# A change to a kernel

A Trainium2 kernel in Tile. Each change is traced through the code before it is run; then its result is given, and at the end why.

## The inputs

From the reference program:

~~~python
D_MODEL = 1024
BATCH = 1
SEQ = 512
DEPTH = 2
CTX_LEN = 256
GRID_W = 64
N_MIXERS = 4
D_FF = 4 * D_MODEL
NORM_EPS = 1e-6
ROPE_THETA = 10000.0
CONV_W = 4
CONV_PAD = (2, 1)
CHUNK = 64
GDN_QK_HEADS = 8
GDN_V_HEADS = 16
GDN_HEAD_DIM = 128
GDN_KEY_DIM = GDN_QK_HEADS * GDN_HEAD_DIM
GDN_VALUE_DIM = GDN_V_HEADS * GDN_HEAD_DIM
GDN_CONV_DIM = 2 * GDN_KEY_DIM + GDN_VALUE_DIM
GDN_IN_DIM = GDN_CONV_DIM + GDN_VALUE_DIM + 4 * GDN_V_HEADS
RET_HEADS = 4
RET_DK = 256
RET_DV = 512
RET_KEY_DIM = RET_HEADS * RET_DK
RET_VALUE_DIM = RET_HEADS * RET_DV
RET_IN_DIM = 2 * RET_KEY_DIM + 2 * RET_VALUE_DIM
LRU_WIDTH = 1280
LRU_BLOCKS = 10
LRU_BLOCK_W = LRU_WIDTH // LRU_BLOCKS
LRU_C = 8.0
SWA_Q_HEADS = 16
SWA_KV_HEADS = 4
SWA_GROUP = SWA_Q_HEADS // SWA_KV_HEADS
SWA_HEAD_DIM = 64
SWA_WINDOW = 128
SWA_BLOCK = 128
SWA_Q_DIM = SWA_Q_HEADS * SWA_HEAD_DIM
SWA_KV_DIM = SWA_KV_HEADS * SWA_HEAD_DIM
SWA_IN_DIM = SWA_Q_DIM + 2 * SWA_KV_DIM
~~~

The reference program's inputs, by name, type and shape:

~~~text
x: float32 [1, 512, 1024]
c: float32 [1, 1024]
ctx: float32 [1, 256, 1024]
c_ctx: float32 [1024]
norm_mix_g: float32 [2, 1024]
norm_ffn_g: float32 [2, 1024]
w_mod: float32 [2, 1024, 6144]
b_mod: float32 [2, 6144]
w_ff1: float32 [2, 1024, 4096]
w_ff2: float32 [2, 4096, 1024]
norm_out_g: float32 [1024]
gdn_w_in: float32 [1, 1024, 6208]
gdn_conv_w: float32 [1, 4, 4096]
gdn_a_log: float32 [1, 2, 16]
gdn_dt_bias: float32 [1, 2, 16]
gdn_norm_g: float32 [1, 128]
gdn_w_out: float32 [1, 2048, 1024]
ret_w_in: float32 [1, 1024, 6144]
ret_decay_logit: float32 [1, 2, 4]
ret_norm_g: float32 [1, 2048]
ret_w_out: float32 [1, 2048, 1024]
lru_w_in: float32 [0, 1024, 2560]
lru_conv_w: float32 [0, 4, 1280]
lru_conv_b: float32 [0, 1280]
lru_w_gate: float32 [0, 2, 10, 128, 256]
lru_b_gate: float32 [0, 2, 10, 256]
lru_lambda: float32 [0, 2, 1280]
lru_w_out: float32 [0, 1280, 1024]
swa_w_in: float32 [0, 1024, 1536]
swa_sink: float32 [0, 16]
swa_w_out: float32 [0, 1024, 1024]
~~~

## The kernel

This version passes the check below. Parts that the changes do not touch are left out, as marked.

~~~python
import math
import itertools
from contextlib import ExitStack
import concourse.bass as bass
import concourse.tile as tile
from concourse import mybir
from concourse.masks import make_identity
from concourse._compat import with_exitstack
F32 = mybir.dt.float32
F32R = mybir.dt.float32r
AF = mybir.ActivationFunctionType
ALU = mybir.AluOpType
PSUM = bass.MemoryType.PSUM
DRAM = bass.MemoryType.DRAM
D = 1024
NC_T = 256
NL_T = 512
T = NC_T + NL_T
NT = T // 128
DFF = 4096
EPS = 1e-6
NCH = 6
CH = 128
NEG = -1.0e30
YD = 1
PRI = 300
PS = 250
P2 = 400
ZN = (6,)
GATE = 6
SC0 = (3, 4)
RG = 2
WP = 200
ORDER0 = ((0,), (1,), (2, 3), (4, 5))
GROUPS = [(0, 1), (3, 4), (2, 5)]
class Trunk:
    def __init__(self, ctx, tc, ins, out, dbg):
        self.ctx, self.tc, self.nc = ctx, tc, tc.nc
        self.i, self.out, self.dbg = ins, out, dbg or {}
    def pool(self, es, name, bufs=1, **kw):
        if kw.get("space") is not DRAM:
            kw.setdefault("reuse_waits", "tile")
        return es.enter_context(self.tc.tile_pool(name=name, bufs=bufs, **kw))
    def split(self, hi, lo, src, scale=None):
        nc = self.nc
        if scale is None:
            nc.scalar.activation(out=hi, in_=src, func=AF.Copy)
            nc.vector.tensor_tensor(out=lo, in0=src, in1=hi.bitcast(F32), op=ALU.subtract)
        else:
            nc.scalar.activation(out=hi, in_=src, func=AF.Copy, scale=scale)
            nc.vector.scalar_tensor_tensor(
                out=lo, in0=src, scalar=scale, in1=hi.bitcast(F32), op0=ALU.mult, op1=ALU.subtract
            )
    def w_cols(self, src, parts=2):
        n = 8 // parts
        res = []
        for h in range(parts):
            raw = self.wraw.tile([128, n, 128], F32, tag="raw", name="raw")
# ... lines 59 to 63 left out
            hl = self.whl.tile([128, 2, n, 128], F32R, tag="hl", name="hl")
# ... lines 65 to 67 left out
    def w_block(self, w, row, col):
        raw = self.wraw.tile([128, 2, 512], F32, tag="raw", name="raw")
        self.nc.sync.dma_start(
            out=raw, in_=w[row:row + 256, col:col + 512].rearrange("(k p) f -> p k f", p=128))
        hl = self.whl.tile([128, 2, 2, 512], F32R, tag="hl", name="hl")
        self.split(hl[:, 0], hl[:, 1], raw)
        return hl
    def gemm_t(self, ps, w, xt, t0, n):
        nc = self.nc
        for k in range(8):
            for i, (a, b) in enumerate(((0, 0), (0, 1), (1, 0))):
                nc.tensor.matmul(
                    ps, lhsT=w(a, k), rhs=xt[:, b, k, t0:t0 + n],
                    start=(k == 0 and i == 0), stop=(k == 7 and i == 2))
    def setup(self):
        nc, ctx = self.nc, self.ctx
        self.const = self.pool(ctx, "const")
        self.dram = self.pool(ctx, "dram", space=DRAM)
        self.ident = self.const.tile([128, 128], F32, name="ident")
        make_identity(nc, self.ident)
        self.ones = self.const.tile([128, 2], F32, name="ones")
        nc.vector.memset(self.ones, 1.0)
        self.mhalf = self.const.tile([128, 1], F32, name="mhalf")
        nc.vector.memset(self.mhalf, -0.5)
        self.onr = self.const.tile([128, 128], F32R, name="onr")
        nc.vector.tensor_copy(self.onr, self.ones[:, 0:1].to_broadcast([128, 128]))
        self.cst = self.const.tile([128, 16], F32, name="cst")
        self.modd = self.dram.tile([2, 2, 6 * D], F32, name="modd")
        self.xd = [self.dram.tile([T, D], F32, name=f"xd{n}") for n in range(2)]
        self.strips = self.dram.tile([4, 128, 896 + 640], F32, name="strips")
        self.xt = self.const.tile([128, 2, 8, T], F32R, name="xt")
    def rsq(self, out, in_):
        self.nc.gpsimd.tensor_tensor(
            out=out, in0=in_, in1=self.mhalf[:in_.shape[0]].to_broadcast(list(in_.shape)), op=ALU.pow
        )
    def mod_start(self, mp, pps, tag):
        nc = self.nc
        crow = mp.tile([16, 128], F32, name="crow")
        nc.sync.dma_start(out=crow[0:8], in_=self.i["c"].rearrange("o (k p) -> (o k) p", p=128))
        nc.sync.dma_start(out=crow[8:16], in_=self.i["c_ctx"].rearrange("(k p) -> k p", p=128))
        cs = mp.tile([40, 128], F32, name="cs")
# ... lines 109 to 111 left out
        ps = pps.tile([128, 40], F32, tag=tag, name="cps")
        nc.tensor.transpose(ps, cs, self.ident[:40, :40])
        nc.vector.tensor_copy(self.cst, ps[:, 0:16])
        col = mp.tile([128, 3, 8], F32, name="col")
# ... lines 116 to 118 left out
    def mod_cols(self, mp, pps, tags, col, xr):
        nc = self.nc
        vec = mp.tile([128, 2, 8, 2], F32, name="vec")
        for q in range(4):
            for ch in (1, 0):
                raw = mp.tile([128, 8, 256], F32, tag="mraw", name="mraw", bufs=4)
                c0 = ch * D + q * 256
                nc.sync.dma_start(
                    out=raw, in_=self.i["w_mod"][0, :, c0:c0 + 256].rearrange("(k p) f -> p k f", p=128))
                pr = pps.tile([2, 256], F32, tag=tags[ch], name="mps")
                for k in range(8):
                    nc.tensor.matmul(pr, lhsT=self.cst[:, k:16:8], rhs=raw[:, k], start=(k == 0), stop=(k == 7))
                row = mp.tile([2, 256], F32, tag="mrow", name="mrow", bufs=2)
                nc.scalar.activation(out=row, in_=pr, func=AF.Copy)
                ps = pps.tile([128, 2, 2], F32, tag="pp", name="mtps")
                for j in range(2):
                    nc.tensor.transpose(ps[:, j], row[:, j * 128:(j + 1) * 128], self.ident[0:2, 0:2])
                for j in range(2):
                    k = 2 * q + j
                    if ch:
                        nc.vector.tensor_scalar(
                            out=vec[:, 1, k], in0=ps[:, j], scalar1=col[:, 1, k:k + 1], scalar2=col[:, 2, k:k + 1],
                            op0=ALU.add, op1=ALU.mult)
                    else:
                        nc.vector.tensor_scalar(
                            out=vec[:, 0, k], in0=ps[:, j], scalar1=col[:, 0, k:k + 1], scalar2=None, op0=ALU.add)
                yield
            if q:
                self.mod_apply(vec, q - 1, xr)
        self.mod_apply(vec, 3, xr)
    def mod_apply(self, vec, q, xr):
        nc = self.nc
        for k in (2 * q, 2 * q + 1):
            hi, lo = self.xt[:, 0, k], xr[:, k]
            for v, t0, n in ((0, NC_T, NL_T), (1, 0, NC_T)):
                sh, sc = vec[:, 0, k, v:v + 1], vec[:, 1, k, v:v + 1]
                nc.scalar.activation(
                    out=hi[:, t0:t0 + n], in_=lo[:, t0:t0 + n], func=AF.Identity, scale=sc, bias=sh)
                nc.vector.tensor_scalar(
                    out=lo[:, t0:t0 + n], in0=lo[:, t0:t0 + n], scalar1=sc, scalar2=sh,
                    op0=ALU.mult, op1=ALU.add)
            nc.vector.tensor_tensor(
                out=self.xt[:, 1, k], in0=lo, in1=hi.bitcast(F32), op=ALU.subtract)
    def mod_part(self, mp, pps, ptag, l, ch, n, n_v, nk, eng=None, rb=1):
        nc = self.nc
        eng = eng or nc.vector
        col = ch * D + n * 256
        accs = [mp.tile([128, 256], F32, tag=f"ma{v}", name=f"ma{v}") for v in range(n_v)]
        for f in range(8 // nk):
            raw = mp.tile([128, nk, 256], F32, tag="mraw", name="mraw", bufs=rb)
            nc.sync.dma_start(
                out=raw,
                in_=self.i["w_mod"][l, f * nk * 128:(f + 1) * nk * 128, col:col + 256].rearrange(
                    "(k p) f -> p k f", p=128))
            for k in range(nk):
                for v in range(n_v):
                    c = self.cst[:, v * 8 + f * nk + k:v * 8 + f * nk + k + 1]
                    if f == 0 and k == 0:
                        eng.tensor_scalar(
                            out=accs[v], in0=raw[:, k], scalar1=c, scalar2=None, op0=ALU.mult)
                    else:
                        eng.scalar_tensor_tensor(
                            out=accs[v], in0=raw[:, k], scalar=c, in1=accs[v], op0=ALU.mult, op1=ALU.add)
        yield
        hls = []
        for v in range(n_v):
            hl = mp.tile([128, 2, 256], F32R, tag=f"mhl{v}", name="mhl")
            with self.after("ACT", "DVE"):
                self.split(hl[:, 0], hl[:, 1], accs[v])
            hls.append(hl)
        yield
        for v in range(n_v):
            hl = hls[v]
            ps = pps.tile([128, 256], F32, tag=ptag, name="mps2")
            with self.after("PE"):
                for a in range(2):
                    nc.tensor.matmul(ps, lhsT=self.onr, rhs=hl[:, a], start=(a == 0), stop=(a == 1))
            m = mp.tile([128, 256], F32, tag=f"ma{v}", name="mb")[0:1]
            nc.sync.dma_start(out=m, in_=self.i["b_mod"][l:l + 1, col:col + 256])
            nc.vector.tensor_tensor(out=m, in0=ps[0:1], in1=m, op=ALU.add)
            nc.sync.dma_start(out=self.modd[l, v:v + 1, col:col + 256], in_=m)
    def mod_rows(self, mp, pps, ptag, l, ch, n):
        nc = self.nc
        col = ch * D + n * 128
        m = mp.tile([2, 128], F32, tag="mrow", name="mrow")
        nc.sync.dma_start(out=m, in_=self.i["b_mod"][l:l + 1, col:col + 128].partition_broadcast(2))
        raw = mp.tile([128, 8, 128], F32, tag="mraw", name="mraw")
        nc.sync.dma_start(out=raw, in_=self.i["w_mod"][l, :, col:col + 128].rearrange("(k p) f -> p k f", p=128))
        yield
        ps = pps.tile([128, 128], F32, tag=ptag, name="mps2")
        with self.after("PE"):
            for k in range(8):
                g = 32 * (k % 4)
                nc.tensor.matmul(
                    ps[g:g + 2], lhsT=self.cst[:, k:k + 9:8], rhs=raw[:, k],
                    start=(k < 4), stop=(k >= 4), tile_position=(0, g))
        for g in range(4):
            nc.vector.tensor_tensor(out=m, in0=ps[32 * g:32 * g + 2], in1=m, op=ALU.add)
        nc.sync.dma_start(out=self.modd[l, :, col:col + 128], in_=m)
    def bcast(self, pool, tag, ap, bufs=None):
        t = pool.tile([128, D], F32, tag=tag, name=tag, **({"bufs": bufs} if bufs else {}))
        self.nc.sync.dma_start(out=t, in_=ap.partition_broadcast(128))
        return t
    def norm_vecs(self, pool, l, g, sh, sc, n_v):
        nc = self.nc
        gb = self.bcast(pool, "gb", g)
        res = []
        for v in range(n_v):
            a = self.bcast(pool, f"nsc{v}", self.modd[l, v, sc * D:(sc + 1) * D])
            nc.vector.scalar_tensor_tensor(out=a, in0=a, scalar=1.0, in1=gb, op0=ALU.add, op1=ALU.mult)
            b = pool.tile([128, 8], F32, tag=f"nsh{v}", name="nsh")
            nc.sync.dma_start(out=b, in_=self.modd[l, v, sh * D:(sh + 1) * D].rearrange("(k p) -> p k", p=128))
            res.append((a, b))
        return res
    def norm_stat(self, pool, x):
        nc = self.nc
        junk = pool.tile([128, D], F32, tag="njunk", name="njunk")
        ms = pool.tile([128, 1], F32, tag="nms", name="nms", bufs=4)
        nc.scalar.activation(out=junk, in_=x, func=AF.Square, accum_out=ms)
        r = pool.tile([128, 1], F32, tag="nr", name="nr", bufs=4)
        nc.vector.tensor_scalar(out=r, in0=ms, scalar1=1.0 / D, scalar2=EPS, op0=ALU.mult, op1=ALU.add)
        self.rsq(r, r)
        return r, junk
    def norm_t(self, pool, pps, ptag, x, vec, t0, r=None):
        nc, xt = self.nc, self.xt
        if r is None:
            r, xn = self.norm_stat(pool, x)
        else:
            xn = pool.tile([128, D], F32, tag="njunk", name="njunk")
        nc.vector.scalar_tensor_tensor(out=xn, in0=x, scalar=r, in1=vec[0], op0=ALU.mult, op1=ALU.mult)
        for half in range(2):
            ps = pps.tile([128, 4, 128], F32, tag=ptag, name="nps")
            for k in range(4):
                nc.tensor.transpose(ps[:, k, :], xn[:, (half * 4 + k) * 128:(half * 4 + k + 1) * 128], self.ident)
            for k in range(4):
                b = vec[1][:, half * 4 + k:half * 4 + k + 1]
                hi, lo = (xt[:, n, half * 4 + k, t0:t0 + 128] for n in range(2))
                nc.scalar.activation(out=hi, in_=ps[:, k], func=AF.Identity, bias=b)
                nc.vector.scalar_tensor_tensor(
                    out=lo, in0=ps[:, k], scalar=b, in1=hi.bitcast(F32), op0=ALU.add, op1=ALU.subtract)
    def src_x(self, t):
        if t < 2:
            return self.i["ctx"][0, t * 128:(t + 1) * 128, :]
        return self.i["x"][0, (t - 2) * 128:(t - 1) * 128, :]
    def layer0_mix(self):
        nc = self.nc
        es_a = ExitStack()
        es_b = ExitStack()
        self.psg = self.pool(es_a, "psg", space=PSUM)
        self.gc = ("gl", 2)
        psk = self.pool(es_a, "psk", space=PSUM)
        self.wraw = self.pool(es_a, "wraw0", bufs=2)
        self.whl = self.pool(es_a, "whl0", bufs=3)
        keep = self.pool(es_a, "keep")
        with ExitStack() as es:
            npool = self.pool(es, "n0", bufs=2)
            mpool = self.pool(es, "m0")
            wpool = self.pool(es, "m1")
            col = self.mod_start(mpool, psk, "kk0")
            raw = mpool.tile([128, 8, T], F32, name="xraw")
            def x_tile(t):
                x = npool.tile([128, D], F32, tag="x0", name="x0", bufs=3)
                nc.sync.dma_start(out=x, in_=self.src_x(t))
                r, xn = self.norm_stat(npool, x)
                nc.vector.tensor_scalar(out=xn, in0=x, scalar1=r, scalar2=None, op0=ALU.mult)
                for half in range(2):
                    ps = psk.tile([128, 4, 128], F32, tag=("uo0", "uo1")[half], name="nps")
                    for k in range(4):
                        nc.tensor.transpose(ps[:, k, :], xn[:, (half * 4 + k) * 128:(half * 4 + k + 1) * 128], self.ident)
                    dst = raw[:, half * 4:half * 4 + 4, t * 128:(t + 1) * 128]
                    if half:
                        nc.scalar.activation(out=dst, in_=ps, func=AF.Copy)
                    else:
                        nc.vector.tensor_copy(dst, ps)
            mods = self.mod_cols(wpool, psk, ("kk0", "kk1"), col, raw)
            for ts in ORDER0:
                next(mods)
                for t in ts:
                    x_tile(t)
            for _ in mods:
                pass
        self.gdn_globals(keep, psk)
        self.gdn_buffers(keep)
        scan = self.pool(es_a, "scan")
        prep = self.pool(es_b, "prep")
        self.yd = self.dram.tile([16, 128, T], F32, name="yd")
        self.zd = self.dram.tile([16, 128, T], F32, name="zd")
        zs = iter(range(16))
        def fill_z():
            h = next(zs, None)
            if h is not None:
                self.z_tile(h, prep)
        st = [{} for _ in range(8)]
        self.mark = {}
        free = ("kk0", "kk1", "uo0", "uo1")
        s1 = [self.gdn_s1(p, st[p], psk, scan, prep) for p in range(8)]
        sv = [self.gdn_sv(p, st[p], prep) for p in range(8)]
        s2 = [self.gdn_s2(p, st[p], psk, scan, prep, free if p == 0 else ("pp",)) for p in range(8)]
        hi = lambda: self.tc.high_priority(PRI)
        for _ in s1[0]:
            pass
        self.gdn_bt(0, st[0], prep)
        n = 0
        while True:
            with hi():
                if next(s2[0], 0) == 0:
                    for _ in self.gdn_iv(0, st[0], psk, prep, free):
                        pass
                    self.gdn_kn(0, st[0], psk, scan)
                    self.gdn_kn(1, st[0], psk, scan)
                    self.gdn_bt(1, st[1], prep)
                    break
            if n == 0:
                fill_z()
            if n in (5, 6):
                next(sv[0])
            elif 7 <= n < 10:
                next(s1[1], None)
            elif n >= 12 and n % 2 == 0 and n < 26:
                fill_z()
            n += 1
        es_l = ExitStack()
        mods = [
            self.mod_rows(prep, psk, "pp", 0, ch, q) for ch in (2, 3, 4) for q in range(8)]
        mods = itertools.chain(*mods)
        ys = []
        for p in range(8):
            g1 = s1[p + 2] if p < 6 else iter(())
            gv = sv[p + 1] if p < 7 else iter(())
            g2 = s2[p + 1] if p < 7 else iter(())
            for n in range(12):
                with hi():
                    self.gdn_step(p, n // 2, n % 2, st[p], psk, scan)
                with self.tc.high_priority(P2):
                    if n == 1:
                        self.gdn_kn(2, st[p], psk, scan)
                    while ys and ys[0][0] <= 12 * p + n:
                        _, q, k = ys.pop(0)
                        self.gdn_y2(q, k, st[q], psk, self.mark["DVE"])
                    for k, last in enumerate((1, 4, 5)):
                        if n == 2 * last + 1:
                            self.gdn_y(p, k, st[p], psk, scan, scan)
                            ys.append((12 * p + n + YD, p, k))
                    for _ in range(4):
                        next(g2, None)
                    if n == GATE and p < 7:
                        for _ in g2:
                            pass
                        for _ in self.gdn_iv(p + 1, st[p + 1], psk, prep, gate=self.mark["ACT"]):
                            pass
                    if n in (9, 10) and p < 7:
                        self.gdn_kn(n - 9, st[p + 1], psk, scan)
                if p < 7:
                    if n in (3, 5):
                        next(gv, None)
                    with self.tc.high_priority(PS):
                        if n in (0, 2, 4):
                            next(g1, None)
                        if n == 6 and p < 6:
                            self.gdn_bt(p + 2, st[p + 2], prep)
                    if n in ZN or (n == 9 and p == 6):
                        fill_z()
                    if n in (3, 6, 9, 11):
                        next(mods, None)
                elif n == 1:
                    es_b.close()
                    prep = self.pool(es_l, "last")
                elif n % 3 == 0:
                    fill_z()
        with hi():
            for _, q, k in ys:
                self.gdn_y2(q, k, st[q], psk, None)
        for _ in range(16):
            fill_z()
        es_l.close()
        self.es_gdn = es_a
    def gemm_pair(self, w):
        pl = self.psg.tile([128, 512], F32, tag="gl", name="gl", bufs=2)
        self.gemm_t(pl, w, self.xt, NC_T, NL_T)
        pc = self.psg.tile([128, 256], F32, tag=self.gc[0], name="gc", bufs=self.gc[1])
        self.gemm_t(pc, w, self.xt, 0, NC_T)
        return ((pl, NC_T, NL_T), (pc, 0, NC_T))
    def z_tile(self, h, prep):
        nc = self.nc
        w = self.w_cols(self.i["gdn_w_in"][0][:, 4096 + h * 128:4096 + (h + 1) * 128])
        zs = prep.tile([128, T], F32, tag="acc", name="zs", bufs=2)
        for ps, t0, n in self.gemm_pair(w):
            nc.scalar.activation(out=zs[:, t0:t0 + n], in_=ps, func=AF.Silu)
        nc.sync.dma_start(out=self.zd[h], in_=zs)
    def gdn_globals(self, keep, psk):
        nc = self.nc
        self.cw = keep.tile([128, 128], F32, name="cw")
        self.ng = keep.tile([128, 1], F32, name="ng")
        nc.sync.dma_start(out=self.ng, in_=self.i["gdn_norm_g"].rearrange("o p -> p o"))
        self.gs = keep.tile([128, 4, 16, NCH], F32, name="gs")
        self.eg = keep.tile([128, 2, 16, NCH], F32, name="eg")
        self.egl = keep.tile([128, 2, 16, NCH], F32, name="egl")
        self.gt = keep.tile([128, 2, 16, NCH], F32, name="gt")
        self.mask = keep.tile([128, 2, CH], F32, name="mask")
        self.gd = self.dram.tile([2, 16, T], F32, name="gd")
        gld = self.dram.tile([2, 16, NCH], F32, name="gld")
        with ExitStack() as es:
            gp = self.pool(es, "gp")
            cwr = gp.tile([128, 128], F32, name="cwr")
            nc.sync.dma_start(out=cwr, in_=self.i["gdn_conv_w"][0].rearrange("w (t p) -> (w t) p", p=128))
            ps = psk.tile([128, 128], F32, tag="pp", name="cwps")
            nc.tensor.transpose(ps, cwr, self.ident)
            nc.vector.tensor_copy(self.cw, ps)
            nc.vector.memset(self.mask, 0.0)
            m = self.mask
            nc.gpsimd.affine_select(
                out=m[:, 0, :], in_=m[:, 0, :], pattern=[[1, CH]], compare_op=ALU.is_ge, fill=NEG,
                base=0, channel_multiplier=-1,
            )
            nc.gpsimd.affine_select(
                out=m[:, 1, :], in_=m[:, 1, :], pattern=[[-1, CH]], compare_op=ALU.is_ge, fill=NEG,
                base=0, channel_multiplier=1,
            )
            def load_ab(raw, k0, n):
                nc.vector.memset(raw, 0.0)
                for d in range(2):
                    for ab in range(2):
                        c0 = 6144 + d * 32 + ab * 16
                        o0 = ab * 64 + d * 32
                        nc.sync.dma_start(
                            out=raw[:, :, o0:o0 + 16],
                            in_=self.i["gdn_w_in"][0, k0 * 128:(k0 + n) * 128, c0:c0 + 16].rearrange(
                                "(k p) f -> p k f", p=128))
            segs = self.gemm_pair(self.w_cols(load_ab))
            dtb = gp.tile([64, 1], F32, name="dtb")
            na = gp.tile([64, 1], F32, name="na")
            nc.vector.memset(dtb, 0.0)
            nc.vector.memset(na, 0.0)
            for d in range(2):
                nc.sync.dma_start(
                    out=dtb[d * 32:d * 32 + 16], in_=self.i["gdn_dt_bias"][0, d:d + 1].rearrange("o p -> p o"))
                nc.sync.dma_start(
                    out=na[d * 32:d * 32 + 16], in_=self.i["gdn_a_log"][0, d:d + 1].rearrange("o p -> p o"))
            nc.scalar.activation(out=na, in_=na, func=AF.Exp)
            nc.vector.tensor_scalar_mul(na, na, -1.0)
            gb = gp.tile([128, T], F32, name="gb")
            xa = gp.tile([64, T], F32, name="xa")
            for ps, t0, n in segs:
                nc.scalar.activation(out=gb[64:128, t0:t0 + n], in_=ps[64:128], func=AF.Sigmoid)
                nc.vector.tensor_scalar(
                    out=xa[:, t0:t0 + n], in0=ps[0:64], scalar1=dtb, scalar2=None, op0=ALU.add)
            e = gp.tile([64, T], F32, name="e")
            nc.scalar.activation(out=e, in_=xa, func=AF.Abs)
            nc.scalar.activation(out=e, in_=e, func=AF.Exp, scale=-1.0)
            nc.vector.tensor_scalar_add(e, e, 1.0)
            nc.scalar.activation(out=e, in_=e, func=AF.Ln)
            nc.vector.scalar_tensor_tensor(out=xa, in0=xa, scalar=0.0, in1=e, op0=ALU.max, op1=ALU.add)
            nc.vector.tensor_scalar(out=xa, in0=xa, scalar1=na, scalar2=None, op0=ALU.mult)
            cm = gp.tile([64, T], F32, name="cm")
            nc.vector.memset(cm, 1.0)
            nc.vector.memset(cm[0:32, 0:T:CH], 0.0)
            nc.vector.memset(cm[32:64, CH - 1:T:CH], 0.0)
            nc.vector.tensor_tensor_scan(
                out=gb[0:32], data0=cm[0:32], data1=xa[0:32], initial=0.0, op0=ALU.mult, op1=ALU.add)
            nc.vector.tensor_tensor_scan(
                out=gb[32:64, ::-1], data0=cm[32:64, ::-1], data1=xa[32:64, ::-1], initial=0.0,
                op0=ALU.mult, op1=ALU.add)
            for d in range(2):
                nc.sync.dma_start(out=self.gd[d], in_=gb[d * 32:d * 32 + 16])
            gl = gp.tile([64, NCH], F32, name="gl")
            nc.vector.tensor_copy(gl[0:32], gb[0:32, CH - 1:T:CH])
            nc.vector.tensor_copy(gl[32:64], gb[32:64, 0:T:CH])
            for d in range(2):
                nc.sync.dma_start(out=gld[d], in_=gl[d * 32:d * 32 + 16])
            glb = gp.tile([128, 2, 16, NCH], F32, name="glb")
            nc.sync.dma_start(out=glb, in_=gld.partition_broadcast(128))
            nc.scalar.activation(out=self.gt, in_=glb, func=AF.Exp)
            for tg in range(2):
                ps = psk.tile([128, 3, 128], F32, tag="pp", name="gtps")
                for t in range(3):
                    nc.tensor.transpose(
                        ps[:, t, :], gb[:, (tg * 3 + t) * 128:(tg * 3 + t + 1) * 128], self.ident)
                for q in range(4):
                    nc.vector.tensor_scalar_mul(
                        self.gs[:, q, :, tg * 3:tg * 3 + 3].rearrange("p r t -> p t r"),
                        ps[:, :, q * 32:q * 32 + 16], 1.0 if q < 2 else -1.0)
            nc.vector.tensor_tensor(out=self.egl, in0=glb, in1=self.gs[:, 0:2], op=ALU.subtract)
            nc.scalar.activation(out=self.egl, in_=self.egl, func=AF.Exp)
            nc.scalar.activation(out=self.eg, in_=self.gs[:, 0:2], func=AF.Exp)
    def gdn_buffers(self, keep):
        nc = self.nc
        self.qkd = [[keep.tile([128, 2 * NCH, CH], F32, name=f"qkd{d}{n}") for d in range(2)] for n in range(2)]
        self.tt = [[keep.tile([128, 2 * NCH, CH], F32, name=f"tt{d}{n}") for d in range(2)] for n in range(2)]
        self.v64 = keep.tile([128, 2 * NCH, 64], F32, name="v64")
        self.u = keep.tile([128, 1024], F32, name="u")
        for t in self.tt[0] + [self.v64, self.u] + self.tt[1]:
            nc.gpsimd.memset(t, 0.0)
        self.ud = [self.dram.tile([2, 2 * NCH, 4, 32, 32], F32, name=f"ud{n}") for n in range(2)]
        self.vd = [self.dram.tile([2, 2 * NCH, 4, 32, 32], F32, name=f"vd{n}") for n in range(2)]
    def conv_tile(self, prep, tile_i):
        nc = self.nc
        w = self.w_cols(self.i["gdn_w_in"][0][:, tile_i * 128:(tile_i + 1) * 128])
        c = [self.cw[:, j * 32 + tile_i:j * 32 + tile_i + 1] for j in range(4)]
        segs = self.gemm_pair(w)
        acc = prep.tile([128, T], F32, tag="acc", name="acc", bufs=2)
        for ps, t0, n in segs:
            nc.scalar.activation(out=acc[:, t0:t0 + n], in_=ps, func=AF.Copy, scale=c[2])
            for j, a, b in ((0, 2, 0), (1, 1, 0), (3, 0, 1)):
                m = n - max(a, b)
                nc.vector.scalar_tensor_tensor(
                    out=acc[:, t0 + a:t0 + a + m], in0=ps[:, b:b + m], scalar=c[j], in1=acc[:, t0 + a:t0 + a + m],
                    op0=ALU.mult, op1=ALU.add)
        return acc
    def gdn_s1(self, p, st, psk, scan, prep):
        nc = self.nc
        kq = scan.tile([128, NCH, 2 * CH], F32, tag="kq", name="kq", bufs=3)
        st["kq"] = kq
        acc = self.conv_tile(prep, 8 + p).rearrange("p (c i) -> p c i", i=CH)
        nc.scalar.activation(out=kq[:, :, 0:CH], in_=acc, func=AF.Silu)
        yield
        acc = self.conv_tile(prep, p).rearrange("p (c i) -> p c i", i=CH)
        nc.scalar.activation(out=kq[:, :, CH:2 * CH], in_=acc, func=AF.Silu)
        yield
        ps = psk.tile([128, 2, NCH], F32, tag="pp", name="ssps")
        for hf in range(2):
            sq = prep.tile([128, 3, 2, CH], F32, tag="acc", name="sq", bufs=2)
            nc.scalar.activation(
                out=sq.rearrange("p c a i -> p c (a i)"), in_=kq[:, hf * 3:hf * 3 + 3], func=AF.Square)
            for c in range(3):
                for a in range(2):
                    nc.tensor.matmul(
                        ps[:, a, hf * 3 + c:hf * 3 + c + 1], lhsT=sq[:, c, a], rhs=self.ones[:, 0:1],
                        start=True, stop=True)
        ssk = prep.tile([128, NCH], F32, tag="ssk", name="ssk")
        sg = scan.tile([128, NCH], F32, tag="sg", name="sg", bufs=3)
        nc.vector.tensor_scalar_add(ssk, ps[:, 0], EPS)
        nc.vector.tensor_scalar(
            out=sg, in0=ps[:, 1], scalar1=128.0 * EPS, scalar2=EPS + 128.0 * EPS * EPS, op0=ALU.mult, op1=ALU.add)
        rk = prep.tile([128, NCH], F32, tag="rk", name="rk")
        self.rsq(rk, ssk)
        nk = scan.tile([128, NCH], F32, tag="nk", name="nk", bufs=3)
        nc.vector.scalar_tensor_tensor(out=nk, in0=ssk, scalar=-1.0, in1=rk, op0=ALU.mult, op1=ALU.mult)
        nc.gpsimd.tensor_tensor(out=rk, in0=rk, in1=rk, op=ALU.mult)
        w = prep.tile([128, 2, 2, NCH], F32, tag="w", name="w", bufs=2)
        we = scan.tile([128, 2, 2, NCH], F32, tag="we", name="we", bufs=3)
        hs = slice(2 * p, 2 * p + 2)
        for d in range(2):
            nc.gpsimd.tensor_tensor(
                out=w[:, d], in0=self.gs[:, 2 + d, hs], in1=rk.unsqueeze(1).to_broadcast([128, 2, NCH]), op=ALU.mult)
            nc.gpsimd.tensor_tensor(out=we[:, d], in0=w[:, d], in1=self.egl[:, d, hs], op=ALU.mult)
        st.update(sg=sg, nk=nk, we=we, w=w)
    def gdn_sv(self, p, st, prep):
        vt = prep.tile([128, 2, T], F32, tag="vt", name="vt")
        st["vt"] = vt
        for h in range(2):
            acc = self.conv_tile(prep, 16 + 2 * p + h)
            self.nc.scalar.activation(out=vt[:, h], in_=acc, func=AF.Silu)
            yield
    def gdn_bt(self, p, st, prep):
        nc = self.nc
        w = st["w"]
        bt = st["bt"] = []
        shape = [128, 2 * NCH, CH]
        for d in range(2):
            e = prep.tile(shape, F32, tag=f"e{d}", name=f"e{d}")
            for h in range(2):
                nc.sync.dma_start(
                    out=e[:, h * NCH:(h + 1) * NCH].rearrange("p c i -> p (c i)"),
                    in_=self.gd[d, 2 * p + h].partition_broadcast(128))
            g = self.gs[:, d, 2 * p:2 * p + 2].rearrange("p h c -> p (h c)")
            nc.gpsimd.tensor_tensor(out=e, in0=e, in1=g.unsqueeze(2).to_broadcast(shape), op=ALU.subtract)
            nc.gpsimd.tensor_tensor(
                out=e, in0=e, in1=self.mask[:, d].unsqueeze(1).to_broadcast(shape), op=ALU.add)
            nc.scalar.activation(out=e, in_=e, func=AF.Exp)
            wd = w[:, d].rearrange("p h c -> p (h c)")
            nc.gpsimd.tensor_tensor(out=e, in0=e, in1=wd.unsqueeze(2).to_broadcast(shape), op=ALU.mult)
            bt.append(e)
    def gdn_s2(self, p, st, psk, scan, prep, tags=("pp",)):
# ... lines 592 to 595 left out
        for g in range(3):
            ps = psk.tile([128, 2, 2 * CH], F32, tag=tags[g % len(tags)], name="kkps")
# ... lines 598 to 609 left out
        btt = prep.tile([128, 2 * NCH, 32], F32, tag="b32", name="btt", bufs=2)
        gsl = [slice(g * 32, (g + 1) * 32) for g in range(4)]
        off32 = prep.tile([128, 2 * NCH, 32], F32, tag="off32", name="off32")
        off64 = prep.tile([128, 2 * NCH, 64], F32, tag="off64", name="off64")
# ... lines 614 to 635 left out
        for c in range(30, 0, -1):
            n = 31 - c
            tmp = prep.tile([128, 256], F32, tag="tmp", name="tmp")
# ... lines 639 to 646 left out
    def gdn_iv(self, p, st, psk, prep, tags=("pp",), gate=None):
# ... lines 648 to 650 left out
        N = 2 * NCH
# ... lines 652 to 658 left out
        v32 = prep.tile([128, N, 32], F32, tag="b32", name="v32", bufs=2)
        xd = prep.tile([128, N, 32], F32, tag="b32", name="xdg", bufs=2)
# ... lines 661 to 672 left out
        ps = psk.tile([128, N, 32], F32, tag=next(tags), name="ivps")
# ... lines 674 to 677 left out
        pc = prep.tile([128, N, 32], F32, tag="b32", name="pc", bufs=2)
        nc.scalar.activation(out=pc, in_=ps, func=AF.Copy)
        yield
        px = psk.tile([128, N, 32], F32, tag=next(tags), name="ivps3")
# ... lines 682 to 687 left out
        ps = psk.tile([128, N, 32], F32, tag=next(tags), name="ivps2")
# ... lines 689 to 699 left out
        pc2 = prep.tile([128, N, 64], F32, tag="pc2", name="pc2")
        for hf in range(2):
            cs = range(hf * NCH, (hf + 1) * NCH)
            ps = psk.tile([128, NCH, 64], F32, tag=next(tags), name="ivps4")
# ... lines 704 to 713 left out
        for hf in range(2):
            cs = range(hf * NCH, (hf + 1) * NCH)
            ps = psk.tile([128, NCH, 64], F32, tag=next(tags), name="ivps5")
# ... lines 717 to 729 left out
    def gdn_kn(self, k, st, psk, scan):
        nc = self.nc
        kq, vt, nk = st["kq"], st["vt"], st["nk"]
        kn = scan.tile([128, 2, CH], F32, tag=f"kn{k}", name="kn")
        nv = scan.tile([128, 2, 2, 128], F32, tag=f"nv{k}", name="nv")
        ps = psk.tile([128, 2, CH], F32, tag="py", name="knps")
# ... lines 736 to 739 left out
        ps = psk.tile([128, 2, 2, 128], F32, tag="py", name="nvps")
# ... lines 741 to 745 left out
    def gdn_step(self, p, step, d, st, psk, scan):
# ... lines 747 to 751 left out
        if not st["o"].get(c, None):
            for k, grp in enumerate(GROUPS):
                if c in grp:
                    ot = scan.tile([128, 2, 256], F32, tag=f"o{k}", name="o")
# ... lines 756 to 761 left out
        bank = psk.tile([128, 512], F32, tag=f"kk{d}", name=f"kk{d}")
# ... lines 763 to 765 left out
        if s is not None:
            nc.tensor.matmul(bank[:, 0:256], lhsT=kq[:, c, 0:CH], rhs=s, start=True, stop=True)
            nc.tensor.matmul(bank[:, 256:512], lhsT=kq[:, c, CH:2 * CH], rhs=s, start=True, stop=True)
            r = scan.tile([128, 256], F32, tag=f"ru{d}", name="r")
# ... lines 770 to 773 left out
            qs = scan.tile([128, 256], F32, tag=f"un{d}", name="qs") if seen else o
# ... lines 775 to 782 left out
        uo = psk.tile([128, 512], F32, tag=f"uo{d}", name=f"uo{d}")
# ... lines 784 to 786 left out
        if not last:
            und = scan.tile([128, 256], F32, tag=f"ru{d}", name="und")
# ... lines 789 to 791 left out
        un = scan.tile([128, 256], F32, tag=f"un{d}", name="un")
        self.mark["ACT"] = nc.scalar.activation(out=un, in_=uo[:, 0:256], func=AF.Copy).ins
        if not last:
            mm = nc.tensor.matmul(bank[:, 0:256], lhsT=kn, rhs=und, start=True, stop=True)
            self.mark["PE"] = mm.ins
            if s is None:
                s = st["s"][d] = scan.tile([128, 256], F32, tag=f"s{d}", name="s")
# ... lines 799 to 804 left out
        for h in range(2):
            nc.tensor.matmul(
                uo[:, 256 + h * 128:384 + h * 128], lhsT=st["qkd"][d][:, h * NCH + c, :], rhs=un[:, hv[h]],
                start=True, stop=True)
        if not seen and qs is None:
            nc.vector.tensor_copy(o, uo[:, 256:512])
        else:
            nc.vector.tensor_tensor(out=o, in0=uo[:, 256:512], in1=o, op=ALU.add)
    def gdn_y(self, p, k, st, psk, scan, prep):
        nc = self.nc
        o, sg = st["o", k].rearrange("p c (h e) -> p c h e", h=2), st["sg"]
        ms = prep.tile([128, 2, 2], F32, tag="ms", name="ms", bufs=2)
        y = prep.tile([128, 2, 2, CH], F32, tag="y", name="y")
# ... lines 818 to 827 left out
    def gdn_y2(self, p, k, st, psk, gate):
# ... lines 829 to 835 left out
        ps = psk.tile([128, 2, 2, CH], F32, tag="py", name="yps")
# ... lines 837 to 844 left out
    def tail_pools(self, es, whl=5, raw=2):
        self.wraw = self.pool(es, "wraw", bufs=raw)
        self.whl = self.pool(es, "whl", bufs=whl)
    def proj(self, acc, pss, lhs, w, row, tiles, first, done=None, job=lambda: None, gate=None):
        nc = self.nc
        hls = {}
        def one(t, hf):
            ps = pss.tile([128, 512], F32, tag="n", name="pn")
            for k in range(4):
                for n, (a, b) in enumerate(((0, 0), (1, 0), (0, 1))):
                    m = nc.tensor.matmul(
                        ps, lhsT=lhs(a, k, t), rhs=hls[hf][k // 2][:, b, k % 2],
                        start=(k == 0 and n == 0), stop=(k == 3 and n == 2))
            self.mark["PE"] = m.ins
            dst = acc[:, t, hf * 512:(hf + 1) * 512]
            if done is not None:
                pool, vecs = gate
                g = pool.tile([128, 512], F32, tag="gtmp", name="gtmp", bufs=2)
# ... lines 863 to 883 left out
    def residual(self, pool, acc, t, gate, src):
        nc = self.nc
        x = pool.tile([128, D], F32, tag="rx", name="rx", bufs=2)
        nc.sync.dma_start(out=x, in_=src)
        a = acc[:, t]
        nc.vector.tensor_tensor(out=a, in0=a, in1=gate, op=ALU.mult)
        nc.gpsimd.tensor_tensor(out=a, in0=a, in1=x, op=ALU.add)
    def after(self, *engines):
        es = ExitStack()
        for e in engines:
            es.enter_context(self.tc.issue_after(self.mark[e]))
        return es
    def gates(self, rp, l, ch, n_v):
        return [self.bcast(rp, f"gate{v}", self.modd[l, v, ch * D:(ch + 1) * D]) for v in range(n_v)]
    def end_pools(self, es, l, ch, n_v, vec_args):
        rp = self.pool(es, "rp")
        gates = self.gates(rp, l, ch, n_v)
        vecs = self.norm_vecs(rp, *vec_args) if vec_args else None
        return rp, gates, vecs
    def out0(self):
        nc = self.nc
        with ExitStack() as es:
            big = self.pool(es, "o0acc")
            acc = big.tile([128, NT, D], F32, name="o0acc")
# ... lines 908 to 912 left out
            def done(t):
                rp, gates, vecs = end
                nc.sync.dma_start(out=self.xd[0][t * 128:(t + 1) * 128, :], in_=acc[:, t])
                self.norm_t(rp, psn, "t", acc[:, t], vecs[1 if t < 2 else 0], t * 128)
            for g in range(4):
                yhs = []
                for k in range(4):
                    yt = big.tile([128, T], F32, tag="yt", name="yt", bufs=2)
                    zt = big.tile([128, T], F32, tag="zt", name="zt", bufs=2)
# ... lines 922 to 924 left out
                    yh = big.tile([128, 2, T], F32R, tag="yh", name="yh", bufs=5)
# ... lines 926 to 936 left out
    def ffn(self, l, xs, xo):
        nc, xt = self.nc, self.xt
        tiles = [2, 3, 4, 5, 0, 1] if l == 0 else [2, 3, 4, 5]
        with ExitStack() as es:
            big = self.pool(es, f"f{l}big")
            acc = big.tile([128, NT, D], F32, name=f"facc{l}")
# ... lines 943 to 955 left out
            def done(t):
                x = acc[:, t]
                if l == 0:
                    nc.sync.dma_start(out=xo[t * 128:(t + 1) * 128, :], in_=x)
                    self.norm_t(rp, psn, "t", x, vecs[1 if t < 2 else 0], t * 128)
                else:
                    r, _ = self.norm_stat(rp, x)
                    nc.vector.scalar_tensor_tensor(out=x, in0=x, scalar=r, in1=og, op0=ALU.mult, op1=ALU.mult)
                    nc.sync.dma_start(out=self.out[0, (t - 2) * 128:(t - 1) * 128, :], in_=x)
            for b in range(8):
# ... lines 966 to 969 left out
                def square(segs):
                    h = hp.tile([128, 2, T], F32R, tag="h", name="fh", bufs=5)
                    for ps, t0, n in segs:
                        r = hp.tile([128, 512], F32, tag="r", name="fr", bufs=2)[:, 0:n]
                        nc.scalar.activation(out=r, in_=ps, func=AF.Relu)
                        self.mark["ACT"] = nc.scalar.activation(out=h[:, 0, t0:t0 + n], in_=r, func=AF.Square).ins
                        nc.vector.tensor_tensor(out=r, in0=r, in1=r, op=ALU.mult)
                        self.mark["DVE"] = nc.vector.tensor_tensor(
                            out=h[:, 1, t0:t0 + n], in0=r, in1=h[:, 0, t0:t0 + n].bitcast(F32),
                            op=ALU.subtract).ins
                    hs.append(h)
                begun = []
                for f in range(4):
                    c0 = b * 512 + f * 128
                    with self.tc.high_priority(WP) if b == 0 and f < 2 else ExitStack():
                        w = self.w_cols(self.i["w_ff1"][l][:, c0:c0 + 128], 1)
                    if l == 0:
                        square(self.gemm_pair(w))
                    else:
                        pl = psg.tile([128, 512], F32, tag="gl", name="gl", bufs=2)
                        if b == 0 and f < 2:
                            self.gemm_t(pl[:, 0:384], w, xt, NC_T, 384)
                            begun.append((pl, w))
# ... lines 993 to 1003 left out
                if b == 7:
                    for _ in jobs:
                        pass
                if l == 0 and b == 6:
                    gates = self.gates(rp, l, 5, 2)
                    vecs = self.norm_vecs(rp, 1, self.i["norm_mix_g"][1], 0, 1, 2)
# ... lines 1010 to 1026 left out
    def layer1_mix(self, xs, xo):
        nc, xt = self.nc, self.xt
        with ExitStack() as es:
            late = self.pool(es, "rlate")
            acc = late.tile([128, 4, D], F32, name="racc")
            self.ro = [late.tile([128, 512], F32, name=f"ro{n}") for n in range(4)]
# ... lines 1033 to 1036 left out
            gcol = big.tile([128, 16], F32, name="gcol")
            gr = big.tile([16, 128], F32, name="gr")
            nc.sync.dma_start(out=gr, in_=self.i["ret_norm_g"].rearrange("o (t p) -> (o t) p", p=128))
            ps = pss.tile([128, 16], F32, tag="n", name="gps")
# ... lines 1041 to 1045 left out
            cosb = hp.tile([128, 512], F32, name="cosb")
            sinb = hp.tile([128, 512], F32, name="sinb")
# ... lines 1048 to 1051 left out
                def __getitem__(_, ix):
                    return accv[ix[1]][:, ix[2]] if len(ix) == 3 else accv[ix[1]]
            end = {}
            def fin():
                es_q.close()
                rp, gates, vecs = self.end_pools(es_v, 1, 2, 1, (1, self.i["norm_ffn_g"][1], 3, 4, 1))
                for t in (2, 3, 4, 5):
                    self.residual(rp, Acc(), t, gates[0], xs[t * 128:(t + 1) * 128, :])
                def done(t):
                    nc.sync.dma_start(out=xo[t * 128:(t + 1) * 128, :], in_=accv[t])
                    self.norm_t(rp, psg, "g", accv[t], vecs[0], t * 128)
                return done, (rp, gates)
# ... lines 1064 to 1066 left out
    def ret_strips(self, sp):
        nc = self.nc
        strips = self.strips
        lg = sp.tile([128, 8], F32, name="lg")
        e = sp.tile([128, 8], F32, name="lge")
# ... lines 1072 to 1079 left out
        for o0, w in [(n * 224, 224) for n in range(4)] + [(896, 320), (896 + 320, 320)]:
            dl = sp.tile([128, 320], F32, tag="dl", name="dl")[:, 0:w]
            dp = sp.tile([128, 320], F32, tag="dp", name="dp")[:, 0:w]
            dn = sp.tile([128, 320], F32, tag="dn", name="dn")[:, 0:w]
# ... lines 1084 to 1094 left out
            for h in range(4):
                a = sp.tile([128, 320], F32, tag="sa", name="sa", bufs=2)[:, 0:w]
                b = sp.tile([128, 320], F32, tag="sb", name="sb")[:, 0:w]
# ... lines 1098 to 1106 left out
    def ret_qk(self, col, psg, hp, cosb, sinb, tag, with_ctx):
        nc, xt = self.nc, self.xt
        src = self.i["ret_w_in"][0][:, col:col + 256].rearrange("(k p) (b a f) -> a b p k f", p=128, b=2, a=2)
        out = hp.tile([128, 2, 2, T if with_ctx else 512], F32R, tag=tag, name=tag)
        l0 = NC_T if with_ctx else 0
        pl = []
        for a in range(2):
            def load(raw, k0, n):
                for b in range(2):
                    nc.sync.dma_start(out=raw[:, :, b * 64:(b + 1) * 64], in_=src[a, b])
            with self.tc.high_priority(WP) if col == 0 else ExitStack():
                w = self.w_cols(load, 1)
            p = psg.tile([128, 512], F32, tag="g", name="rl")
            self.gemm_t(p, w, xt, NC_T, NL_T)
            pl.append(p)
            if with_ctx:
                q = psg.tile([128, 512], F32, tag="g", name="rc")
                self.gemm_t(q[:, 0:NC_T], w, xt, 0, NC_T)
                self.split(out[:, 0, a, 0:NC_T], out[:, 1, a, 0:NC_T], q[:, 0:NC_T])
        for a in range(2):
            m = hp.tile([128, 512], F32, tag="t2", name="rm", bufs=4)
            m2 = hp.tile([128, 512], F32, tag="t2", name="rm2", bufs=4)
# ... lines 1129 to 1133 left out
    def ret_head(self, h, psg, pss, vp, hp, cosb, sinb, gcol, acc, fin):
        nc, xt = self.nc, self.xt
        w = self.i["ret_w_in"][0]
        st = hp.tile([128, 1536], F32, tag="st", name="st")
# ... lines 1138 to 1140 left out
        v = vp.tile([128, 2, 6, 512], F32R, tag="rv", name="rv")
        hls = [self.w_block(w, n * 256, 2048 + h * 512) for n in range(4)]
        def nat(ps, t):
            for kk in range(8):
                for n, (a, b) in enumerate(((0, 0), (1, 0), (0, 1))):
                    nc.tensor.matmul(
                        ps, lhsT=xt[:, a, kk, t * 128:(t + 1) * 128], rhs=hls[kk // 2][:, b, kk % 2],
                        start=(kk == 0 and n == 0), stop=(kk == 7 and n == 2))
        def score(jt):
            ps = psg.tile([128, 512], F32, tag="g", name="sc")
            for a in range(2):
                for n, (i, j) in enumerate(((0, 0), (0, 1), (1, 0))):
                    nc.tensor.matmul(
                        ps, lhsT=k[:, i, a, jt * 128:(jt + 1) * 128], rhs=q[:, j, a, :],
                        start=(a == 0 and n == 0), stop=(a == 1 and n == 2))
            o0 = 896 + 128 - jt * 128 if jt < 2 else 384 - (jt - 2) * 128
            pf = hp.tile([128, 512], F32, tag="t2", name="pf", bufs=4)
            nc.vector.tensor_tensor(out=pf, in0=ps, in1=st[:, o0:o0 + 512], op=ALU.mult)
            pt = hp.tile([128, 2, 512], F32R, tag="pt", name="pt", bufs=2)
# ... lines 1160 to 1162 left out
        for t in range(NT):
            ps = pss.tile([128, 512], F32, tag="n", name="rvp")
# ... lines 1165 to 1168 left out
        pvs = [pss.tile([128, 512], F32, tag="n", name="pv") for _ in range(4)]
        for jt in range(NT):
            for it in range(4):
                for n, (i, j) in enumerate(((0, 0), (0, 1), (1, 0))):
                    nc.tensor.matmul(
                        pvs[it], lhsT=pts[jt][:, i, it * 128:(it + 1) * 128], rhs=v[:, j, jt],
                        start=(jt == 0 and n == 0), stop=(jt == 5 and n == 2))
            if len(pts) < NT:
                score(len(pts))
        os_ = []
        for it in range(4):
            o = self.ro[it]
            st6 = vp.tile([128, 6], F32, tag="st6", name="st6", bufs=2)
            mv = vp.tile([128, 2], F32, tag="mv", name="mv", bufs=2)
            nc.vector.bn_stats(out=st6, in_=pvs[it])
            nc.vector.bn_aggr(out=mv, in_=st6)
            r = vp.tile([128, 1], F32, tag="rr", name="rr", bufs=2)
# ... lines 1186 to 1192 left out
        yt = vp.tile([128, 2, 4, 512], F32R, tag="rv", name="ryt")
        for it in range(4):
            ps = (psg if it < RG else pss).tile([128, 512], F32, tag="g" if it < RG else "n", name="rgp")
            nat(ps, it + 2)
            g = vp.tile([128, 512], F32, tag="rgs", name="rgs")
            nc.scalar.activation(out=g, in_=ps, func=AF.Silu)
            nc.vector.tensor_tensor(out=os_[it], in0=os_[it], in1=g, op=ALU.mult)
            ps = psg.tile([128, 4, 128], F32, tag="g", name="rtp")
# ... lines 1201 to 1209 left out
    def run(self):
        self.setup()
        self.layer0_mix()
        self.es_gdn.close()
        self.out0()
        self.ffn(0, self.xd[0], self.xd[1])
        self.layer1_mix(self.xd[1], self.xd[0])
        self.ffn(1, self.xd[0], None)
@with_exitstack
def trunk_kernel(ctx, tc, *aps):
    names = _INS + ["rope_cos", "rope_sin"]
    Trunk(ctx, tc, dict(zip(names, aps[:-1])), aps[-1], None).run()
_INS = [
# ... lines 1223 to 1226 left out
def _rope_tables():
    import numpy as np
    t = np.arange(NL_T)
    nf = 64
    inv = (10000.0 ** (-np.arange(nf, dtype=np.float32) / np.float32(nf))).astype(np.float32)
    row = (t // 64).astype(np.float32)
    col = (t % 64).astype(np.float32)
    ang = np.concatenate([inv[:, None] * row[None], inv[:, None] * col[None]], axis=0).astype(np.float32)
    return np.cos(ang).astype(np.float32), np.sin(ang).astype(np.float32)
def kernel(**inputs):
# ... lines 1237 to 1244 left out
    for n, a in host.items():
        arrays[f"in_{n}"] = a
        aps.append(nc.dram_tensor(f"in_{n}", a.shape, mybir.dt.from_np(a.dtype), kind="ExternalInput").ap())
    out = nc.dram_tensor("out_0", (1, NL_T, D), F32, kind="ExternalOutput").ap()
# ... lines 1249 to 1253 left out
~~~

## The check

Each version is built for the chip and then run in the instruction-level simulator with its race detector on. The run must end, and the outputs must be finite and agree with the reference within bounds. A version can fail by a data race, a semaphore race, a deadlock, NaN or inf, wrong values, a read of memory that it has not written, or a refusal by the build. The simulator fills memory that was never written with NaN and refuses most reads of bytes that still belong to an earlier tile. Tile gives a tile its slot at its first write; tiles of one tag take their slots in the order in which the code first writes them, while other ready work may be reordered; a deadlock over slots is found when the kernel is built.

## Change 1, to the kernel above

~~~diff
--- before.py
+++ after.py
@@ -339,7 +339,7 @@
             n += 1
         es_l = ExitStack()
         mods = [
-            self.mod_rows(prep, psk, "pp", 0, ch, q) for ch in (2, 3, 4) for q in range(8)]
+            self.mod_rows(prep, psk, "py", 0, ch, q) for ch in (2, 3, 4) for q in range(8)]
         mods = itertools.chain(*mods)
         ys = []
         for p in range(8):
@@ -378,7 +378,7 @@
                             self.gdn_bt(p + 2, st[p + 2], prep)
                     if n in ZN or (n == 9 and p == 6):
                         fill_z()
-                    if n in (3, 6, 9, 11):
+                    if n in (4, 5, 6) or n == 3 and p == 0:
                         next(mods, None)
                 elif n == 1:
                     es_b.close()
~~~

### Trace

1. The diff, hunk by hunk.
 - Hunk 1: the tag argument `ptag` of all 24 `mod_rows` generators goes from "pp" to "py". It touches the PSUM tile `mps2` in `psk`, a pool with `bufs=1`.
 - Hunk 2: the test that advances `mods` goes from `n in (3, 6, 9, 11)` to `n in (4, 5, 6) or n == 3 and p == 0`. It touches when the tiles `mrow`, `mraw` and `mps2` and the DRAM tile `modd` are written, and how often.

2. Hunk 1, size of the slot. `ps = pps.tile([128, 128], F32, tag=ptag, name="mps2")` is 512 B per partition. Other users of "py" are `knps` [128, 2, 128] at 1 KiB, `nvps` [128, 2, 2, 128] at 2 KiB and `yps` at 2 KiB. The Trainium skill gives a PSUM bank as 2 KiB per partition, so the tag stays at one bank. "pp" still has the 2 KiB `kkps`, so no bank is added.

3. Hunk 1, legality and flags. The eight matmuls write `ps[g:g + 2]` at g = 0, 32, 64, 96, with `start=(k < 4)` and `stop=(k >= 4)`. Each g gets one start (k = g/32) and one later add (k + 4). According to the Trainium skill, the written bits are cleared per bank and per 32-partition quadrant, so the four groups do not clear each other. The adds `in0=ps[32 * g:32 * g + 2], in1=m` take one PSUM input on DVE. The tag alters none of this.

4. Hunk 1, slot order. Can the single "py" slot form a cycle? `mps2` waits for the preceding "py" tile's readers, for its own DMAs, and through `self.after("PE")` for `self.mark["PE"]`, set by an earlier `gdn_step`. Its readers are four DVE adds into `m`, which need nothing issued later. The next `knps`, `nvps` or `yps` then waits on those adds. All these edges point back in code order. Parts of `gdn_kn` and `gdn_y2` are left out, but their printed "py" allocations occur inside one call each and precede any later `mods` step. No cycle is shown.

5. Hunk 2, first trips. Each generator has one bare `yield`, between its loads and its matmuls. At p = 0, n = 3 the first `next` loads generator 0. At n = 4 the second completes generator 0 and loads generator 1. At n = 5 and 6 generators 1 and 2 complete and generator 3 is loaded. `self.mark["PE"]` is set by then, since `gdn_step` has run with `not last`.

6. Hunk 2, total. Finishing 24 chained generators needs 24 yields plus one closing call: 25 calls. Formerly 4 calls for each of p = 0..6 gave 28, three to spare. Now p = 0 gives 4 and p = 1..6 give 3 each: 4 + 18 = 22. Does p = 7 give any? The test stands inside `if p < 7:`; for p = 7 the branches are `elif n == 1: es_b.close()` and `elif n % 3 == 0: fill_z()`. Neither advances `mods`.

7. Is the rest drained later? After the loop come `gdn_y2` for leftover `ys`, `for _ in range(16): fill_z()` and `es_l.close()`. `mods` is a local name, and no printed line of `layer0_mix` takes it up again. So 22 calls complete generators 0 to 20 and leave generator 21 at its yield; 22 and 23 never start.

8. Which bytes are missing? The order is ch in (2, 3, 4), q in 0..7, so 21 is ch 4, q 5. With `col = ch * D + n * 128`, the absent stores are `self.modd[0, :, 4736:5120]`, for both v. `mod_part` could also write `modd`, but the layer-0 channels it takes in `ffn0_jobs` are left out; the earlier 28 calls already covered channel 4.

9. Who reads them? `done` in `out0` uses `vecs[1 if t < 2 else 0]` in `norm_t`. Their construction is left out, but `norm_vecs` reads `self.modd[l, v, sc * D:(sc + 1) * D]`, and the layer-1 calls pair mix with 0, 1 and ffn with 3, 4. Channel 4 is thus the ffn scale, read at 4096:5120. Columns 640..1023 come out NaN by the fill. `a`, after `scalar=1.0, in1=gb`, feeds `xn`, the transposes and `xt`; `ffn(0)` contracts over all eight k.

10. The leftover tiles of generator 21 (`m`, `raw`) are written by DMA and never used; `es_b.close()` merely releases them after those writes.

11. Weighing. The tag move closes in steps 2 to 4. The shortage of three calls is independent of schedule: 384 columns of the layer-0 ffn scale stay unwritten. The build sees a tile with other writes and has a legal program. The DRAM bytes are never written and hold the NaN fill, so the likely report is NaN; the unwritten read is the close alternative.

Verdict before the run: it produces NaN or inf (chance of passing: 3 in 100).

### Result

The version produced NaN or inf.

~~~text
NonfiniteError: modd_72 has 49152 nan elements, 37.5%
~~~

## Trying a fix

Steps 6 to 8 of the trace found this fault. The message's `modd_72` is the `modd` tile, and its 49152 nan elements equal 128 partitions times the 384 unwritten columns, 37.5% of a 128 by 1024 broadcast. Three further `next(mods, None)` calls are needed before `es_b.close()`.

~~~diff
--- before.py
+++ after.py
@@ -379,5 +379,5 @@
                     if n in ZN or (n == 9 and p == 6):
                         fill_z()
-                    if n in (4, 5, 6) or n == 3 and p == 0:
+                    if n in (4, 5, 6) or n == 3 and p < 4:
                         next(mods, None)
                 elif n == 1:
~~~

Now p = 0 to 3 give four calls each and p = 4 to 6 give three each: 16 + 9 = 25, exactly what 24 chained generators need. The last finishes at p = 6, n = 6, before `es_b.close()` at p = 7. Three more steps take the "py" slot at n = 3, between `gdn_kn` at n = 1 and `gdn_y2` at n = 4; its readers need nothing issued later. A slot fault hidden by the NaN is the small remaining risk. Chance of passing: 92 in 100.

The patched version passed the check.

The run confirms that 25 calls finish all 24 generators and that the "py" tag builds and runs beside them; the patched version was not run on a chip. The patch cures the fault and keeps both hunks, giving up only the skipped step at n = 3 for p = 1 to 3. No call is left spare, so a 25th generator would again go unfinished. No run tested the tag hunk alone.

## Why change 1 failed

A generator's code after its `yield` runs only when the chain is advanced again, and an unfinished generator raises no error. That rule comes from the code. Before the change, four calls in each of p = 0 to 6 made 28, more than the 25 needed, which protected the stores without any drain after the loop. On a chip these 384 columns of the scale would likewise never be computed or stored, so the read of them would return whatever the HBM held (not run).

The trace in hindsight. The forecast was right, and steps 6 to 8 decided it. The message names `modd` itself, which places the NaN in the values read from it. Step 9 rests on the left-out construction of `vecs` in `out0`; the message's size fits such a read but does not name the line. Step 4 rests on partly left-out `gdn_kn` and `gdn_y2`; the patched version keeps the same "py" tag, which closes that doubt for the build and the simulator only. Step 11's open choice between NaN and a report of an unwritten read is settled as NaN.

To carry over. When a change alters how often a chain of generators is advanced, count the calls over all loop trips against the yields plus one closing call, and look for a drain after the loop; here 22 calls met a need of 25.
